# Re-timing the relative-bias skew writes and the second compression-weight load in the shared key/value stage before the second layer's first FFN

A Trainium2 kernel in Tile, reviewed for correctness before it was run.

## The reference

~~~python
import math
import numpy as np
import jax
import jax.numpy as jnp
from jax import lax
D_MODEL = 1024
BATCH = 1
SEQ = 512
DEPTH = 2
N_A_LAYERS = DEPTH // 2
N_B_LAYERS = DEPTH - N_A_LAYERS
DN_ALPHA = (2.0 * DEPTH) ** 0.25
DN_BETA = (8.0 * DEPTH) ** -0.25
LN_EPS = 1e-5
FFN_DIM = int(math.ceil(8 * D_MODEL / 3 / 256)) * 256
SGU_HIDDEN = 4 * D_MODEL
SGU_HALF = SGU_HIDDEN // 2
SGU_GROUPS = 8
SGU_GROUP_DIM = SGU_HALF // SGU_GROUPS
SGU_CHUNK = 128
N_HEADS = 16
N_KV_GROUPS = 4
HEADS_PER_GROUP = N_HEADS // N_KV_GROUPS
HEAD_DIM = D_MODEL // N_HEADS
CMP_LEN = 32
CMP_STRIDE = 16
PHI_HIDDEN = 256
SEL_LEN = 64
SEL_TOP_N = 8
N_LOCAL_BLOCKS = 2
WINDOW = 512
NSA_Q_BLOCK = 32
N_KV_SLOTS = 6
REL_BUCKETS = 32
REL_MAX_DIST = 128
NEG = -1e30
kernel_name = 'yoco_gmlp_nsa_macaron_deepnorm'
def layer_norm(x, g, b):
    xf = x.astype(jnp.float32)
    mu = jnp.mean(xf, axis=-1, keepdims=True)
    var = jnp.mean(jnp.square(xf - mu), axis=-1, keepdims=True)
    y = (xf - mu) * lax.rsqrt(var + LN_EPS)
    return (y * g.astype(jnp.float32) + b.astype(jnp.float32)).astype(x.dtype)
def post_norm(x, sub, g, b):
    return layer_norm(DN_ALPHA * x + sub, g, b)
def swiglu(x, w1, w3, w2):
    return (jax.nn.silu(x @ w1) * (x @ w3)) @ w2
def rel_bucket(dist):
    n = jnp.maximum(dist, 0)
    max_exact = REL_BUCKETS // 2
    nf = jnp.maximum(n, 1).astype(jnp.float32)
    large = max_exact + (jnp.log(nf / max_exact) / math.log(REL_MAX_DIST / max_exact)
                         * (REL_BUCKETS - max_exact)).astype(jnp.int32)
    return jnp.where(n < max_exact, n, jnp.minimum(large, REL_BUCKETS - 1))
def chunked_sgu_mixer(x, w_in, ln_g, ln_b, w_s, b_s, w_out):
    B, S, _ = x.shape
    z = jax.nn.gelu(x @ w_in, approximate=False)
    u, v = jnp.split(z, 2, axis=-1)
    v = layer_norm(v, ln_g, ln_b)
    n_chunks = S // SGU_CHUNK
    v = v.reshape(B, n_chunks, SGU_CHUNK, SGU_GROUPS, SGU_GROUP_DIM)
    causal = jnp.tril(jnp.ones((SGU_CHUNK, SGU_CHUNK), dtype=bool))
    w = jnp.where(causal[None], w_s, jnp.zeros_like(w_s))
    mixed = jnp.einsum('gts,bnsgc->bntgc', w, v) + b_s.T[None, None, :, :, None]
    return (u * mixed.reshape(B, S, SGU_HALF)) @ w_out
def compress(kv, pe, w1, b1, w2):
    B, S, G, Dh = kv.shape
    n_sub = CMP_LEN // CMP_STRIDE
    n_chunks = S // CMP_STRIDE
    n_cmp = n_chunks - n_sub + 1
    chunks = kv.reshape(B, n_chunks, CMP_STRIDE, G, Dh)
    blocks = jnp.concatenate([chunks[:, i:i + n_cmp] for i in range(n_sub)], axis=2)
    blocks = blocks + pe[None, None, :, None, :]
    flat = blocks.transpose(0, 1, 3, 2, 4).reshape(B, n_cmp, G, CMP_LEN * Dh)
    return jax.nn.gelu(flat @ w1 + b1, approximate=False) @ w2
def nsa_shared_kv(h, kv_w, cmp_pe, cmp_w1, cmp_b1, cmp_w2):
    B, S, _ = h.shape
    kv = (h @ kv_w).reshape(B, S, N_KV_SLOTS, N_KV_GROUPS, HEAD_DIM)
    k_cmp = compress(kv[:, :, 0], cmp_pe[0], cmp_w1[0], cmp_b1[0], cmp_w2[0])
    v_cmp = compress(kv[:, :, 1], cmp_pe[1], cmp_w1[1], cmp_b1[1], cmp_w2[1])
    n_sel = S // SEL_LEN
    k_sel = kv[:, :, 2].reshape(B, n_sel, SEL_LEN, N_KV_GROUPS, HEAD_DIM).transpose(0, 3, 1, 2, 4)
    v_sel = kv[:, :, 3].reshape(B, n_sel, SEL_LEN, N_KV_GROUPS, HEAD_DIM).transpose(0, 3, 1, 2, 4)
    pad = ((0, 0), (WINDOW, 0), (0, 0), (0, 0))
    k_win = jnp.pad(kv[:, :, 4], pad)
    v_win = jnp.pad(kv[:, :, 5], pad)
    return (k_cmp, v_cmp, k_sel, v_sel, k_win, v_win)
def masked_softmax(s, mask):
    p = jax.nn.softmax(jnp.where(mask, s, NEG), axis=-1)
    return jnp.where(mask, p, 0.0)
def cmp_to_sel_overlap(n_cmp, n_sel):
    i = np.arange(n_cmp)[:, None]
    j = np.arange(n_sel)[None, :]
    ov = (i * CMP_STRIDE < (j + 1) * SEL_LEN) & (i * CMP_STRIDE + CMP_LEN > j * SEL_LEN)
    return ov.astype(np.float32)
def nsa_mixer(h, shared, w_qg, w_o, rel_table):
    k_cmp, v_cmp, k_sel, v_sel, k_win, v_win = shared
    B, S, _ = h.shape
    G, HG, Dh, QB = N_KV_GROUPS, HEADS_PER_GROUP, HEAD_DIM, NSA_Q_BLOCK
    qg = h @ w_qg
    q = qg[..., :N_HEADS * Dh].reshape(B, S, G, HG, Dh) * (Dh ** -0.5)
    gates = jax.nn.sigmoid(qg[..., N_HEADS * Dh:]).reshape(B, S, G, HG, 3)
    n_qb = S // QB
    n_cmp = k_cmp.shape[1]
    n_sel = k_sel.shape[2]
    n_top = min(SEL_TOP_N, n_sel)
    overlap = jnp.asarray(cmp_to_sel_overlap(n_cmp, n_sel))
    cmp_end = jnp.arange(n_cmp, dtype=jnp.int32) * CMP_STRIDE + (CMP_LEN - 1)
    sel_ids = jnp.arange(n_sel, dtype=jnp.int32)
    b_idx = jnp.arange(B)[:, None, None]
    g_idx = jnp.arange(G)[None, :, None]
    g_idx4 = jnp.arange(G)[None, :, None, None]
    tbl_g = rel_table.reshape(REL_BUCKETS, G, HG)
    def head_bias(dist):
        return rel_table[rel_bucket(dist)].reshape(dist.shape + (G, HG)).transpose(2, 3, 0, 1).astype(jnp.float32)
    def block(args):
        q_b, g_b, q0 = args
        t = q0 + jnp.arange(QB, dtype=jnp.int32)
        dist_c = t[:, None] - cmp_end[None, :]
        mask_c = dist_c >= 0
        s_c = jnp.einsum('bqghd,bngd->bghqn', q_b, k_cmp).astype(jnp.float32) + head_bias(dist_c)
        p_c = masked_softmax(s_c, mask_c)
        o_c = jnp.einsum('bghqn,bngd->bqghd', p_c.astype(v_cmp.dtype), v_cmp)
        imp = jnp.einsum('bghqn,nj->bgqj', p_c, overlap)
        cur = t // SEL_LEN
        valid = sel_ids[None, :] <= cur[:, None]
        forced = valid & ((sel_ids[None, :] == 0) | (sel_ids[None, :] > cur[:, None] - N_LOCAL_BLOCKS))
        imp = jnp.where(forced, -NEG, jnp.where(valid, imp, NEG))
        _, idx = lax.top_k(imp, n_top)
        flat = idx.reshape(B, G, QB * n_top)
        k_g = k_sel[b_idx, g_idx, flat].reshape(B, G, QB, n_top * SEL_LEN, Dh)
        v_g = v_sel[b_idx, g_idx, flat].reshape(B, G, QB, n_top * SEL_LEN, Dh)
        pos = (idx[..., None] * SEL_LEN + jnp.arange(SEL_LEN, dtype=jnp.int32)).reshape(B, G, QB, n_top * SEL_LEN)
        dist_s = t[None, None, :, None] - pos
        mask_s = (dist_s >= 0)[:, :, None]
        bias_s = tbl_g[rel_bucket(dist_s), g_idx4].transpose(0, 1, 4, 2, 3).astype(jnp.float32)
        s_s = jnp.einsum('bqghd,bgqkd->bghqk', q_b, k_g).astype(jnp.float32) + bias_s
        p_s = masked_softmax(s_s, mask_s)
        o_s = jnp.einsum('bghqk,bgqkd->bqghd', p_s.astype(v_g.dtype), v_g)
        k_w = lax.dynamic_slice_in_dim(k_win, q0, WINDOW + QB, axis=1)
        v_w = lax.dynamic_slice_in_dim(v_win, q0, WINDOW + QB, axis=1)
        pos_w = q0 - WINDOW + jnp.arange(WINDOW + QB, dtype=jnp.int32)
        dist_w = t[:, None] - pos_w[None, :]
        mask_w = (dist_w >= 0) & (dist_w < WINDOW) & (pos_w[None, :] >= 0)
        s_w = jnp.einsum('bqghd,bkgd->bghqk', q_b, k_w).astype(jnp.float32) + head_bias(dist_w)
        p_w = masked_softmax(s_w, mask_w)
        o_w = jnp.einsum('bghqk,bkgd->bqghd', p_w.astype(v_w.dtype), v_w)
        return g_b[..., 0:1] * o_c + g_b[..., 1:2] * o_s + g_b[..., 2:3] * o_w
    q_blocks = q.reshape(B, n_qb, QB, G, HG, Dh).swapaxes(0, 1)
    g_blocks = gates.reshape(B, n_qb, QB, G, HG, 3).swapaxes(0, 1)
    starts = jnp.arange(n_qb, dtype=jnp.int32) * QB
    out = lax.map(block, (q_blocks, g_blocks, starts))
    out = out.swapaxes(0, 1).reshape(B, S, N_HEADS * Dh)
    return out @ w_o
def setup_inputs(seed: int = 0) -> dict:
    key = jax.random.key(seed)
    ks = jax.random.split(key, 24)
    f32 = jnp.float32
    def nrm(k, shape, scale):
        return jax.random.normal(k, shape, f32) * scale
    kv_scale = jnp.array([1.0, DN_BETA, 1.0, DN_BETA, 1.0, DN_BETA], f32)[None, :, None]
    kv_w = (nrm(ks[13], (D_MODEL, N_KV_SLOTS, N_KV_GROUPS * HEAD_DIM), D_MODEL ** -0.5) * kv_scale)
    return {
        'x': nrm(ks[0], (BATCH, SEQ, D_MODEL), 1.0),
        'rel_table': nrm(ks[1], (REL_BUCKETS, N_HEADS), 0.5),
        'ln_g': 1.0 + nrm(ks[2], (DEPTH, 3, D_MODEL), 0.05),
        'ln_b': nrm(ks[3], (DEPTH, 3, D_MODEL), 0.02),
        'ffn_w1': nrm(ks[4], (DEPTH, 2, D_MODEL, FFN_DIM), D_MODEL ** -0.5),
        'ffn_w3': nrm(ks[5], (DEPTH, 2, D_MODEL, FFN_DIM), D_MODEL ** -0.5),
        'ffn_w2': nrm(ks[6], (DEPTH, 2, FFN_DIM, D_MODEL), DN_BETA * FFN_DIM ** -0.5),
        'sgu_w_in': nrm(ks[7], (N_A_LAYERS, D_MODEL, SGU_HIDDEN), D_MODEL ** -0.5),
        'sgu_ln_g': 1.0 + nrm(ks[8], (N_A_LAYERS, SGU_HALF), 0.05),
        'sgu_ln_b': nrm(ks[9], (N_A_LAYERS, SGU_HALF), 0.02),
        'sgu_w_s': nrm(ks[10], (N_A_LAYERS, SGU_GROUPS, SGU_CHUNK, SGU_CHUNK), 0.05),
        'sgu_b_s': 1.0 + nrm(ks[11], (N_A_LAYERS, SGU_GROUPS, SGU_CHUNK), 0.05),
        'sgu_w_out': nrm(ks[12], (N_A_LAYERS, SGU_HALF, D_MODEL), DN_BETA * SGU_HALF ** -0.5),
        'kv_w': kv_w.reshape(D_MODEL, N_KV_SLOTS * N_KV_GROUPS * HEAD_DIM),
        'cmp_pe': nrm(ks[14], (2, CMP_LEN, HEAD_DIM), 0.5),
        'cmp_w1': nrm(ks[15], (2, CMP_LEN * HEAD_DIM, PHI_HIDDEN), (CMP_LEN * HEAD_DIM) ** -0.5),
        'cmp_b1': nrm(ks[16], (2, PHI_HIDDEN), 0.02),
        'cmp_w2': nrm(ks[17], (2, PHI_HIDDEN, HEAD_DIM), PHI_HIDDEN ** -0.5),
        'nsa_w_qg': nrm(ks[18], (N_B_LAYERS, D_MODEL, N_HEADS * HEAD_DIM + 3 * N_HEADS), D_MODEL ** -0.5),
        'nsa_w_o': nrm(ks[19], (N_B_LAYERS, N_HEADS * HEAD_DIM, D_MODEL), DN_BETA * (N_HEADS * HEAD_DIM) ** -0.5),
    }
def reference(x, rel_table, ln_g, ln_b, ffn_w1, ffn_w3, ffn_w2, sgu_w_in, sgu_ln_g, sgu_ln_b, sgu_w_s,
              sgu_b_s, sgu_w_out, kv_w, cmp_pe, cmp_w1, cmp_b1, cmp_w2, nsa_w_qg, nsa_w_o):
    h = x
    shared = None
    for layer in range(DEPTH):
        if layer == N_A_LAYERS:
            shared = nsa_shared_kv(h, kv_w, cmp_pe, cmp_w1, cmp_b1, cmp_w2)
        h = post_norm(h, 0.5 * swiglu(h, ffn_w1[layer, 0], ffn_w3[layer, 0], ffn_w2[layer, 0]),
                      ln_g[layer, 0], ln_b[layer, 0])
        if layer < N_A_LAYERS:
            a = layer
            mix = chunked_sgu_mixer(h, sgu_w_in[a], sgu_ln_g[a], sgu_ln_b[a], sgu_w_s[a], sgu_b_s[a], sgu_w_out[a])
        else:
            bl = layer - N_A_LAYERS
            mix = nsa_mixer(h, shared, nsa_w_qg[bl], nsa_w_o[bl], rel_table)
        h = post_norm(h, mix, ln_g[layer, 1], ln_b[layer, 1])
        h = post_norm(h, 0.5 * swiglu(h, ffn_w1[layer, 1], ffn_w3[layer, 1], ffn_w2[layer, 1]),
                      ln_g[layer, 2], ln_b[layer, 2])
    return h
_drawn_inputs = setup_inputs
def setup_inputs(seed=0):
    import zlib
    import numpy as np
    out = dict(_drawn_inputs(seed))
    spreads = {}
    factors = {'rel_table': 4.711,
     'sgu_ln_g': 21.43,
     'sgu_ln_b': 51.509,
     'sgu_b_s': 5.0,
     'cmp_b1': 24.036}
    for name, (base, spread) in spreads.items():
        noise = np.random.default_rng([zlib.crc32(name.encode()), seed]).standard_normal(out[name].shape)
        drawn = base * np.exp(spread * noise) if base else spread * noise
        out[name] = jnp.asarray(drawn.astype(out[name].dtype))
    for name, factor in factors.items():
        out[name] = (out[name] * factor).astype(out[name].dtype)
    return out
~~~

## The kernel before

This version passed the check below.

Parts that the change does not touch are left out, as marked.

~~~python
import itertools
import math
from contextlib import ExitStack
import concourse.bass as bass
import concourse.tile as tile
from concourse import mybir
from concourse.masks import make_identity
from concourse._compat import with_exitstack
F32 = mybir.dt.float32
F32R = mybir.dt.float32r
AF = mybir.ActivationFunctionType
ALU = mybir.AluOpType
PSUM = bass.MemoryType.PSUM
DRAM = bass.MemoryType.DRAM
P = 128
S = 512
D = 1024
NT = S // P
KD = D // P
FFN = 2816
NF = FFN // P
SGU_HALF = 2048
NSG = SGU_HALF // P
HEADS = 16
GROUPS = 4
HG = 4
DH = 64
NCMP = 31
PHI = 256
ALPHA = (2.0 * 2) ** 0.25
EPS = 1e-5
EPS_RES = EPS / (ALPHA * ALPHA)
NEG = -1e30
NREV = 640
NB = 5
NRAW = 3
NSUM = 4
NSLAB = 24
NPLAIN = 2
TAIL = 4
NLOC = 2
WARM = 10
LAG = 4
ORDER = ((0, 1, 3, 2), (0, 1, 3, 2), (0, 1, 3, 2), (0, 1, 2, 3))
FILL0 = (3, 3, 3, 3, 2, 2, 0, 0)
FILL = (2, 2, 2, 2, 2, 2, 2, 2)
TAGS = ("AA", "AA", "BB", "CD")
TURN = "BBD"
NK = 1
NU = 4
@with_exitstack
def trunk_kernel(
    ctx: ExitStack,
    tc: tile.TileContext,
    x_tok: bass.AP,
    x_feat: bass.AP,
    wall: bass.AP,
    lnp: bass.AP,
    sgu_ln: bass.AP,
    w_s: bass.AP,
    b_s: bass.AP,
    rel: bass.AP,
    onehot: bass.AP,
    cmp_w1: bass.AP,
    cmp_w2: bass.AP,
    cmp_pe: bass.AP,
    cmp_b1: bass.AP,
    out: bass.AP,
):
    nc = tc.nc
    pool = lambda name, bufs, **kw: ctx.enter_context(tc.tile_pool(name=name, bufs=bufs, **kw))
# ... lines 72 to 77 left out
    def bank(tag, name):
        return psum.tile([P, 512], F32, tag=tag, name=name, bufs={"A": 4, "B": 2, "C": 1, "D": 1}[tag])
    ident = const.tile([P, P], F32, name="ident")
    make_identity(nc, ident)
    half_neg = const.tile([P, 1], F32, name="half_neg")
    nc.vector.memset(half_neg, -0.5)
    x_sb = const.tile([P, NT, D], F32, name="x_sb")
    xhi = const.tile([P, 4, 4, 256], F32R, name="xhi")
    xlo = const.tile([P, 4, 4, 256], F32R, name="xlo")
    def slab(name):
        return slabs.tile([P, S], F32, tag="slab", name=name, bufs=NSLAB)
# ... lines 89 to 97 left out
    class Stream:
# ... lines 99 to 105 left out
        def loads_of(self, n, local=False, back=0):
            first = len(self.loads)
            at = self.unit - back
            for u in range(at, at + n):
                self.loads.append((u, 2 if local else self.flip))
                self.flip ^= not local
            self.unit = max(self.unit, at + n)
# ... lines 113 to 127 left out
        def load(self, n=None):
            while self.loaded < (n or len(self.loads)):
# ... lines 130 to 134 left out
                if kind == 2:
                    raw = self.sums_pool.tile([P, 1024], F32, tag="sum", name=f"raw{i}", bufs=NSUM)
                else:
                    raw = stream.tile([P, 1024], F32, tag=f"raw{kind}", name=f"raw{i}", bufs=NRAW)
                self.raws[i] = raw
                self.loaded += 1
                if i >= 4:
                    nc.sync.dma_start(raw, wall[u])
        def retire(self, i):
            del self.raws[i]
# ... lines 145 to 149 left out
        def prepare(self, i, hi, lo):
            kind, *of = self.jobs[i]
            u = of[0]
            if kind == "unit":
                if i < 4:
                    for k in range(2):
                        sl = slice(k * 512, k * 512 + 512)
                        split(hi[:, sl], lo[:, sl], self.raws[u][:, sl])
                        split_x(2 * i + k)
                else:
                    split(hi, lo, self.raws[u])
                self.retire(u)
# ... lines 162 to 171 left out
            elif kind == "sum24":
                a11, a12, a22, a21 = (half(self.raws[u + n], h) for n in range(2) for h in range(2))
                s31, s24 = self.spare.pop() if self.spare else self.new_sums()
                nc.vector.tensor_tensor(half(s31, 1), a22, a21, op=ALU.add)
                nc.vector.tensor_tensor(half(s24, 0), a11, half(s31, 1), op=ALU.add)
# ... lines 177 to 181 left out
            elif kind == "sum31":
                split(hi, lo, self.sums.pop(u))
            else:
                for h, j in enumerate(of):
                    split(half(hi, h), half(lo, h), half(self.raws[j + 1], 0))
                    self.retire(j + 1)
        def new_sums(self):
            return [self.sums_pool.tile([P, 1024], F32, tag="sum", name=f"sum{n}", bufs=NSUM) for n in (31, 24)]
        def pump(self, n=NB):
            while self.cut < len(self.jobs) and (self.cut in self.local or self.ring < n):
                i = self.cut
                self.load()
                if i in self.local:
                    src, bufs = self.local[i]
                else:
                    src, bufs = stream, NB
                    self.ring += 1
                hi = src.tile([P, 1024], F32R, tag="whi", name=f"whi{i}", bufs=bufs)
                lo = src.tile([P, 1024], F32R, tag="wlo", name=f"wlo{i}", bufs=bufs)
# ... lines 201 to 204 left out
        def take(self):
            i = self.taken
            self.taken += 1
            return self.units.pop(i)
        def free(self, n=1):
            for _ in range(n):
# ... lines 211 to 215 left out
    def three(ps, pairs, first, last):
        n = len(pairs)
        for i, ((ah, al), (bh, bl)) in enumerate(pairs):
            nc.tensor.matmul(ps, ah, bh, start=first and i == 0, stop=False)
            nc.tensor.matmul(ps, ah, bl, start=False, stop=False)
            nc.tensor.matmul(ps, al, bh, start=False, stop=last and i == n - 1)
    def feat(ps, w, c0=0, c1=S):
        hi = w[0].rearrange("p (k m) -> p k m", k=KD)
# ... lines 224 to 245 left out
    def rstd_of(var, eps):
        ve = small.tile([P, 1], F32, tag="ve", name="ve")
        nc.vector.tensor_scalar(ve, var, eps, None, op0=ALU.add)
        rs = small.tile([P, 1], F32, tag="rs", name="rs")
        nc.gpsimd.tensor_tensor(rs, ve, half_neg, op=ALU.pow)
        return rs
    def load_ln(src):
        gb = []
        for i in range(4):
            t = slab(f"gb{i}")
            nc.sync.dma_start(t, bass.AP(tensor=src.tensor, offset=src.offset + i * 512, ap=[[0, P], [1, 512]]))
            gb.append(t)
        return gb
    kept = {}
    def ln_tile(t, acc, c, gb, last, keep):
        st = small.tile([P, 2, 6], F32, tag="st", name="st")
# ... lines 262 to 266 left out
        mv = small.tile([P, 2], F32, tag="mv", name="mv")
        nc.vector.bn_aggr(mv, st)
        rs = rstd_of(mv[:, 1:2], EPS_RES)
        for h, sl in enumerate(halves):
            nc.vector.scalar_tensor_tensor(rr[h], rr[h], mv[:, 0:1], gb[h], op0=ALU.subtract, op1=ALU.mult)
            if last and t < NT - 1:
                nc.scalar.activation(rr[h], rr[h], AF.Copy, scale=rs)
                nc.gpsimd.tensor_tensor(x_sb[:, t, sl], rr[h], gb[2 + h], op=ALU.add)
            else:
                nc.vector.scalar_tensor_tensor(x_sb[:, t, sl], rr[h], rs, gb[2 + h], op0=ALU.mult, op1=ALU.add)
            if last:
                nc.sync.dma_start(out[t][:, sl], x_sb[:, t, sl])
        if last:
            return
        for h in range(2):
            pt = bank(TAGS[t][h], f"pt{t}{h}")
            for k in range(4):
                j = 4 * h + k
                nc.tensor.transpose(pt[:, k * P:(k + 1) * P], x_sb[:, t, j * P:(j + 1) * P], ident)
            src = pt.rearrange("p (k m) -> p k m", k=4)
            b, cs = h + 2 * (t // 2), slice((t % 2) * P, (t % 2) * P + P)
# ... lines 288 to 292 left out
    def down(n, rows, c, src, own=None, last=False, keep=False):
        acc = [[bank(TAGS[t][h], f"acc{t}{h}") for h in range(2)] for t in range(NT)]
        def step(t, j, a, w, halves=(0, 1)):
            s, e = j == 0, j == n - 1
            ahi, alo = a(t)
            for i, (st, mv) in enumerate(((ahi, w[0]), (ahi, w[1]), (alo, w[0]))):
                for h in halves:
                    nc.tensor.matmul(acc[t][h], st, mv[:, h * 512:(h + 1) * 512], start=s and i == 0,
                                     stop=e and i == 2)
        if own is not None:
# ... lines 303 to 327 left out
    def split_rows(pool, tiles, first):
        def rows(j):
            if j == 0:
                hi, lo = first
            else:
                hi = pool.tile([P, S], F32R, tag="shi", name="shi", bufs=TAIL + 2)
                lo = pool.tile([P, S], F32R, tag="slo", name="slo", bufs=TAIL + 2)
# ... lines 335 to 350 left out
    def combos(x, fp, own=False, later=False):
        new = lambda n: [fp.tile([P, 4, 256], F32R, tag=f"x{n}{h}", name=f"x{n}{h}", bufs=1) for h in ("hi", "lo")]
        t2, t1, t3 = new("t2"), new("t1"), new("t3")
        own4 = new("t4") if own else None
        t4, then = [], []
        for e in range(2):
# ... lines 357 to 371 left out
            if later:
                then.append(rest)
            else:
                rest()
            if not own:
                t4.append(lambda s4=s4, cs=cs: split(xhi[:, 2, :, cs], xlo[:, 2, :, cs], s4))
        return (t1, t2, t3, own4 or t4) + ((then,) if later else ())
    def double(x, out):
        first = [ws.take() for _ in range(2)]
# ... lines 381 to 387 left out
        def product(ps, w, b, start):
            for k in range(4):
                for i, (st, mv) in enumerate(((0, 0), (0, 1), (1, 0))):
                    nc.tensor.matmul(ps, w[st][:, k, :], b[mv][:, k, :], start=start and k == 0 and i == 0,
                                     stop=k == 3 and i == 2, skip_group_check=True)
        for s in range(2):
# ... lines 394 to 423 left out
    def ffn(idx, last=False, first=False, keep=False, before=None):
# ... lines 425 to 430 left out
        with tc.tile_pool(name=f"up{idx}", bufs=2, reuse_waits="tile") as fp:
            ws.sums_pool = fp
            ws.spare.append(ws.new_sums())
            if before:
                t1, t2, t3, t4 = before(fp)
            elif not first:
                pss = halves("pab")
                x32 = lambda b, e: kept.pop((b, e))
                t1, t2, t3, t4 = combos(x32, fp)
                gate(0, pss[0], pss[1])
                gate(1, pss[2], pss[3])
            else:
                x32 = lambda b, e: xf[:, 4 * (b % 2):4 * (b % 2) + 4, 256 * (b // 2) + e * P:256 * (b // 2) + e * P + P]
                pss = [bank(tag, "pab") for tag in "AACD"]
                for k in range(KD):
                    if k % 2 == 0:
                        w = [a.rearrange("p (k f m) -> p k f m", k=2, f=4) for a in ws.take()]
                    for f in range(4):
                        out = pss[f].rearrange("p (j n) -> p j n", j=2)
                        xk = feat_rows(xhi, k), feat_rows(xlo, k)
                        for i, (st, mv) in enumerate(((0, 0), (0, 1), (1, 0))):
                            nc.tensor.matmul(out, w[st][:, k % 2, f, :], xk[mv], start=k == 0 and i == 0,
                                             stop=k == KD - 1 and i == 2)
                    if k % 2:
                        ws.free()
                    if k == 1:
                        t1, t2, t3, t4, then = combos(x32, fp, later=True)
                    elif k == 5:
                        for f in then:
                            f()
                gate(0, pss[0], pss[1])
                gate(1, pss[2], pss[3])
            for f in t4:
                f()
            x = blocks_of(t1, t2, t3)
            if before:
                shared_k(x)
            def gated(_):
                tmp = fp.tile([P, 768], F32, tag="tmp", name="tmp", bufs=4)
                h = slab(f"h{len(hts)}")
                hts.append(h)
                def first_half(ps):
                    nc.scalar.activation(h[:, :256], ps, AF.Silu, scale=-1.0)
                    nc.vector.tensor_tensor(h, h, tmp[:, :512], op=ALU.mult)
                return (tmp[:, :512], tmp[:, 512:],
                        lambda: nc.scalar.activation(h[:, 256:], tmp[:, 512:], AF.Silu, scale=-1.0), first_half)
            while len(hts) < NF:
                double(x, gated)
                if first and len(hts) == 4:
                    for t in range(NT):
                        nc.sync.dma_start(x_sb[:, t, :], x_tok[t])
            ws.sums_pool = None
        with tc.tile_pool(name=f"dn{idx}", bufs=2, reuse_waits="tile") as fp:
            down(NF, split_rows(fp, hts, early_row(hts[0])), 0.5 / ALPHA, lnp[idx], fp, last, keep)
    def sgu(idx):
        us = [None] * NSG
        with tc.tile_pool(name="sgu", bufs=2, reuse_waits="tile") as sp:
            ws.sums_pool = sp
            for j, ps in enumerate(halves("pu")):
                us[j] = slab(f"u{j}")
                nc.scalar.activation(us[j], ps, AF.Gelu)
            t1, t2, t3, t4 = combos(lambda b, e: kept.pop((b, e)), sp, True)
            wst = sp.tile([P, 8, P], F32, tag="wst", name="wst", bufs=1)
            nc.sync.dma_start(wst, w_s)
            for g in range(8):
                nc.gpsimd.affine_select(wst[:, g, :], wst[:, g, :], pattern=[[1, P]], compare_op=ALU.is_ge,
                                        fill=0.0, base=0, channel_multiplier=-1)
            bst = sp.tile([P, 8, P], F32, tag="bst", name="bst", bufs=1)
            nc.sync.dma_start(bst, bass.AP(tensor=b_s.tensor, offset=b_s.offset, ap=[[0, P], [1, 8 * P]]))
            gb = sp.tile([P, 2, NSG], F32, tag="gb", name="gbf", bufs=1)
            nc.sync.dma_start(gb, sgu_ln)
            x = blocks_of(t1, t2, t3)
            x["t4"] = t4
            stats = sp.tile([P, NT, 4, 6], F32, tag="stats", name="stats", bufs=1)
            v = [[None] * NT for _ in range(4)]
            mvs = []
            def product(ps, b, start):
                w = [[a.rearrange("p (k c) -> p k c", k=2) for a in ws.take()] for _ in range(2)]
                for e in range(2):
                    for k in range(4):
                        cs = slice(e * P, e * P + P)
                        for i, (st, mv) in enumerate(((0, 0), (0, 1), (1, 0))):
                            nc.tensor.matmul(ps[e], b[st][:, k, cs], w[k // 2][mv][:, k % 2, :],
                                             start=start and k == 0 and i == 0, stop=k == 3 and i == 2,
                                             skip_group_check=True)
                ws.free(2)
            def new(c, t):
                v[c][t] = slab(f"v{c}{t}")
                return v[c][t]
            def done(c, t, src, scale=1.0):
# ... lines 521 to 553 left out
            ones = small.tile([P, P], F32, tag="ones", name="ones", bufs=1)
            nc.vector.memset(ones, 1.0)
            rw = [slab(f"rw{h}").rearrange("p (g t) -> p g t", g=4) for h in range(2)]
            for h in range(2):
                ps = bank("B", "prw")
                nc.tensor.matmul(ps, ones, wst[:, 4 * h:4 * h + 4, :].rearrange("p g t -> p (g t)"), start=True,
                                 stop=True)
                nc.scalar.activation(rw[h], ps.rearrange("p (g t) -> p g t", g=4), AF.Copy)
            for t in range(NT):
                mv = small.tile([P, 2], F32, tag="mvv", name="mvv", bufs=NT)
                nc.vector.bn_aggr(mv, stats[:, t, :, :])
                rs = rstd_of(mv[:, 1:2], EPS)
                nb = small.tile([P, 1], F32, tag="nb", name="nb", bufs=NT)
# ... lines 567 to 571 left out
            def mixed(j, m):
                g = j // 2
                ps = bank("B", "pm")
                for n in range(NT):
                    nc.tensor.matmul(ps[:, n * P:(n + 1) * P], v[j // 4][n][:, (j % 4) * P:(j % 4 + 1) * P],
                                     wst[:, g, :], start=True, stop=True)
                b = sp.tile([P, P], F32, tag="b", name="b")
# ... lines 579 to 584 left out
            def mix(j):
                m = mixed(j, sp.tile([P, S], F32, tag="m", name="m", bufs=1))
# ... lines 587 to 599 left out
                    return a, b[:, 256:], lambda: nc.scalar.activation(b[:, 256:], b[:, 256:], AF.Gelu,
                                                                       scale=-1.0), first_half
                double(x, out)
            normal(0)
            plain(4)
            plain(5)
            for j in range(4):
                mix(j)
            normal(1)
            pair(6)
            for j in range(4, 8):
                mix(j)
            normal(2)
            pair(10)
            normal(3)
            for j in range(8, NSG - 2):
                mix(j)
            first = early_row(us[0])
            ms = [mixed(j, slab("m")) for j in range(NSG - 2, NSG)]
            for j, m in zip(range(NSG - 2, NSG), ms):
                plain(j)
                nc.vector.tensor_tensor(us[j], us[j], m, op=ALU.mult)
            ws.sums_pool = None
        with tc.tile_pool(name="dnsgu", bufs=2, reuse_waits="tile") as sp:
            down(NSG, split_rows(sp, us, first), 1.0 / ALPHA, lnp[idx], sp, keep=True)
    v_dr = dram.tile([P, NT, 1024], F32, name="v_dr")
    k_dr = dram.tile([2, 2, 2, P, S], F32, name="k_dr")
    rev_dr = dram.tile([HEADS, NREV], F32, name="rev_dr")
    skew_dr = [dram.tile([P, NREV], F32, name=f"skew_dr{h}") for h in range(HEADS)]
    kc, vc = [], []
    def rel_bias(kp):
        rl = small.tile([32, HEADS], F32, tag="rl", name="rl", bufs=1)
        nc.sync.dma_start(rl, rel)
        oh = slab("oh")
        nc.sync.dma_start(oh[:32, :], onehot)
        ps = bank("A", "prel")
        nc.tensor.matmul(ps[:HEADS, :], rl, oh[:32, :], start=True, stop=True)
        rv = kp.tile([P, 768], F32, tag="tmp", name="rv", bufs=4)
        nc.vector.memset(rv[:HEADS, :NREV], NEG)
        nc.vector.tensor_copy(rv[:HEADS, :S], ps[:HEADS, :])
        nc.sync.dma_start(rev_dr[:, :], rv[:HEADS, :NREV])
        for h in range(HEADS):
            row = rev_dr[h:h + 1, :]
            nc.sync.dma_start(skew_dr[h][:, :],
                              bass.AP(tensor=row.tensor, offset=row.offset, ap=[[0, P], [1, NREV]]))
    def shared_v(kp):
        pe = small.tile([P, 2, 2, 16], F32, tag="pe", name="pe", bufs=1)
        nc.sync.dma_start(pe, cmp_pe)
        b1 = small.tile([P, 2, 2], F32, tag="b1", name="b1", bufs=1)
        nc.sync.dma_start(b1, cmp_b1)
        w2 = slab("w2").rearrange("p (a m c) -> p a m c", a=2, m=2)
        for kv in range(2):
            nc.sync.dma_start(w2[:, kv], cmp_w2[kv])
        pcs = halves("pc")
        fls = []
        for kv in range(2):
            fl = [slab("fl")[:, :4 * GROUPS * NCMP].rearrange("p (j g n) -> p j g n", j=4, g=GROUPS)
                  for _ in range(4)]
            fls.append(fl)
            for gp in range(2):
                ps = pcs[2 * kv + gp]
                for e in range(2):
                    r = slice(e * DH, e * DH + DH)
                    for par in range(2):
                        src = ps[r, :].rearrange("p (n j b) -> p b j n", j=8, b=2)[:, par]
                        o = slice(par * DH, par * DH + DH)
                        for q in range(4):
                            jh, js = q // 2, slice(4 * (q % 2), 4 * (q % 2) + 4)
                            nc.vector.tensor_tensor(
                                fl[q][o, :, 2 * gp + e, :], src[:, js, jh:jh + NCMP],
                                pe[r, kv, par, 4 * q:4 * q + 4].unsqueeze(2).to_broadcast([DH, 4, NCMP]),
                                op=ALU.add)
        sums = combos(lambda b, e: kept.pop((b, e)), kp)
        cws = {}
        def load_cw(kv):
            for q in range(4):
                for h in range(2):
                    cws[kv, q, h] = slab("cw")
                    nc.sync.dma_start(cws[kv, q, h], cmp_w1[kv, q][:, 512 * h:512 * h + 512])
        load_cw(0)
        pvs = [bank(tag, "pv") for tag in "BBCD"]
        for u in range(4):
            w = [a.rearrange("p (k m) -> p k m", k=2) for a in ws.take()]
            for t in range(NT):
                for k in range(2):
                    x = [feat_rows(a, 2 * u + k, t * P, (t + 1) * P) for a in (xhi, xlo)]
                    for i, (st, mv) in enumerate(((0, 0), (0, 1), (1, 0))):
                        nc.tensor.matmul(pvs[t], x[st], w[mv][:, k, :], start=u == k == i == 0,
                                         stop=u == 3 and k == 1 and i == 2)
            ws.free()
        rel_bias(kp)
        for t in range(NT):
            ps = pvs[t]
            for h in range(2):
                vv = slab("vv").bitcast(F32R).rearrange("p (c h d) -> p c h d", c=4, h=2)
                split(vv[:, :, 0, :], vv[:, :, 1, :],
                      ps[:, 256 * h:256 * h + 256].rearrange("p (c d) -> p c d", c=4))
                nc.sync.dma_start(v_dr[:, t, 512 * h:512 * h + 512],
                                  vv.rearrange("p c h d -> p (c h d)").bitcast(F32))
        load_cw(1)
        NC4 = GROUPS * NCMP
        for kv in range(2):
            pss = [bank("A", "ph") for _ in range(2)]
            for q in range(4):
                flat = fls[kv][q].rearrange("p j g n -> p j (g n)")
                for h in range(2):
                    cv = cws.pop((kv, q, h)).rearrange("p (j m) -> p j m", j=2)
                    for j in range(2):
                        for m in range(2):
                            nc.tensor.matmul(pss[m][:, :NC4], cv[:, j, m * P:(m + 1) * P], flat[:, 2 * h + j, :],
                                             start=q == h == j == 0, stop=q == 3 and h == j == 1)
            hid = []
            for m in range(2):
                hd = slab("hd")[:, :NC4]
                nc.scalar.activation(hd, pss[m][:, :NC4], AF.Gelu, bias=b1[:, kv, m:m + 1])
                hid.append(hd)
            compressed.append(lambda kv=kv, hid=hid: finish(kv, hid))
        def finish(kv, hid):
            ps = bank("CD"[kv], "pc2")
            if kv == 0:
                for m in range(2):
                    nc.tensor.matmul(ps[:, :NC4], w2[:, 0, m, :], hid[m], start=m == 0, stop=m == 1)
                pv = ps[:, :NC4].rearrange("p (g n) -> p g n", g=GROUPS)
                for d, c in ((slice(0, NCMP), slice(0, NCMP)), (slice(NCMP, 32), slice(NCMP - 1, NCMP))):
                    split(kc[0][:, :, d], kc[1][:, :, d], pv[:, :, c])
            else:
                for g in range(GROUPS):
                    for m in range(2):
                        nc.tensor.matmul(ps[:NCMP, g * DH:(g + 1) * DH], hid[m][:, g * NCMP:(g + 1) * NCMP],
                                         w2[:, 1, m, 0:DH], start=m == 0, stop=m == 1)
                split(vc[0][:NCMP, :, 0, :], vc[0][:NCMP, :, 1, :],
                      ps[:NCMP, :GROUPS * DH].rearrange("p (g d) -> p g d", g=GROUPS))
        return sums
    compressed = []
    def shared_k(x):
        def out(br):
            a, b = slab("ka"), slab("kb")
            def store(gp, parts):
                hi, lo = (slab(f"k{h}").bitcast(F32R) for h in ("hi", "lo"))
                for c, src in parts:
                    nc.scalar.activation(hi[:, c], src, AF.Copy, scale=-1.0 if gp else 1.0)
                    if gp:
                        nc.vector.scalar_tensor_tensor(lo[:, c], src, -1.0, hi[:, c].bitcast(F32), op0=ALU.mult,
                                                       op1=ALU.subtract)
                    else:
                        nc.vector.tensor_tensor(lo[:, c], src, hi[:, c].bitcast(F32), op=ALU.subtract)
                nc.sync.dma_start(k_dr[br, gp, 0], hi.bitcast(F32))
                nc.sync.dma_start(k_dr[br, gp, 1], lo.bitcast(F32))
            def first_half(ps):
                store(1, ((slice(0, 256), ps), (slice(256, 512), b[:, 256:])))
# ... lines 750 to 754 left out
    def nsa(idx):
        with tc.tile_pool(name="nsa", bufs=2, reuse_waits="tile") as ap:
            qs = [None] * HEADS
            def queries(j, ps):
                for e in range(2):
                    r, o = slice(e * DH, e * DH + DH), slice(DH - e * DH, P - e * DH)
                    q = ap.tile([P, S], F32R, tag="qs", name=f"qs{2 * j + e}", bufs=8)
# ... lines 762 to 774 left out
            for t in range(NT):
                nc.tensor.transpose(pg[:, t * P:(t + 1) * P], gt[:, t * P:(t + 1) * P], ident)
            gates = ap.tile([P, 3, HEADS, NT], F32, tag="gates", name="gates", bufs=1)
            nc.scalar.activation(gates.rearrange("p b h t -> p t h b"),
                                 pg.rearrange("p (t c) -> p t c", t=NT)[:, :, :3 * HEADS]
                                 .rearrange("p t (h b) -> p t h b", b=3), AF.Exp, scale=-1.0)
            nc.vector.tensor_scalar(gates, gates, 1.0, 1.0e37, op0=ALU.add, op1=ALU.min)
            nc.vector.reciprocal(gates, gates)
            nc.gpsimd.affine_select(gates[:, 0, :, 0], gates[:, 0, :, 0], pattern=[[0, HEADS]],
                                    compare_op=ALU.is_ge, fill=0.0, base=-31, channel_multiplier=1)
            queries(0, pss[1])
            queries(1, pss[2])
            env = {}
            def load_group(g):
                gp, r0 = g // 2, (g % 2) * DH
                ks, vt, ub = [], [], []
                for hh in range(HG):
                    u = ap.tile([P, S], F32, tag=f"u{hh}", name=f"u{hh}", bufs=1) if hh < 2 else slab("u")
                    sk = skew_dr[g * HG + hh][:, :]
                    nc.sync.dma_start(u, bass.AP(tensor=sk.tensor, offset=sk.offset + P - 1,
                                                 ap=[[NREV - 1, P], [1, S]]))
                    ub.append(u)
                for br in range(2):
                    kk = []
                    for hl in range(2):
                        k = ap.tile([P, 32 * (1 - br) + S], F32R, tag=f"k{br}{hl}", name=f"k{br}{hl}", bufs=NK)
                        if br == 0:
                            nc.gpsimd.tensor_copy(k[:, :32], kc[hl][:, g, :].bitcast(F32))
                        for half in range(2):
                            nc.sync.dma_start(k[half * DH:half * DH + DH, 32 * (1 - br):].bitcast(F32),
                                              k_dr[br, gp, hl, r0:r0 + DH, :])
                        kk.append(k)
                    ks.append(kk)
                    v = ap.tile([P, NT, P], F32R, tag=f"v{br}", name=f"v{br}", bufs=1)
                    c0 = (br * GROUPS + g) * P
                    nc.sync.dma_start(v.bitcast(F32), v_dr[:, :, c0:c0 + P])
                    vt.append(v)
                env[g] = ks, vt, ub
            def stats():
                return (small.tile([P, HG], F32, tag="mn", name="mn"), small.tile([P, HG], F32, tag="sm", name="sm"))
            def inverse(sm):
                rc = small.tile([P, HG], F32, tag="rc", name="rc")
                nc.vector.reciprocal(rc, sm)
                return rc
            def score(g, qt, br, store):
# ... lines 820 to 824 left out
                joint = cmp and 32 + nk <= S
                c0 = 32 if cmp else 0
                mn, sm = stats()
                per = S // nk
                pr, shared = [], []
                if cmp:
                    mnc, smc = stats()
                    pc = ap.tile([P, HG, 32], F32, tag="pc", name="pc", bufs=3)
                    if not joint:
                        psc = bank("A", "psc")
                def head(hh):
                    q = qs[g * HG + hh]
                    ps = bank("A", "pss")
                    for i in range(2):
                        k = ks[br - 1][i]
                        if joint:
                            nc.tensor.matmul(ps[:, :32 + nk], q[:, qc], k[:, :32 + nk], start=i == 0, stop=i == 1)
                        else:
                            nc.tensor.matmul(ps[:, :nk], q[:, qc], k[:, c0:c0 + nk], start=i == 0, stop=i == 1)
                            if cmp:
                                nc.tensor.matmul(psc[:, hh * 32:hh * 32 + 32], q[:, qc], k[:, :32],
                                                 start=i == 0, stop=i == 1)
                    if hh % per == 0:
                        shared.append(slab("p"))
                    p = shared[-1][:, hh % per * nk:(hh % per + 1) * nk]
                    m0 = 32 if joint else 0
                    nc.vector.tensor_tensor_reduce(
                        out=p[:, :nk], in0=ps[:, m0:m0 + nk], in1=ub[hh][:, S - nk:S], op0=ALU.add, op1=ALU.min,
                        scale=-1.0, scalar=3.0e38, accum_out=mn[:, hh:hh + 1])
                    nc.scalar.activation(p[:, :nk], p[:, :nk], AF.Exp, bias=mn[:, hh:hh + 1], scale=-1.0,
                                         accum_out=sm[:, hh:hh + 1])
                    pr.append(p)
                    if cmp:
                        src = ps[:, :ni] if joint else psc[:, hh * 32:hh * 32 + ni]
                        nc.vector.tensor_tensor_reduce(
                            out=pc[:, hh, :ni], in0=src, in1=ub[hh][:, j0:j0 + 16 * (ni - 1) + 1:16], op0=ALU.add,
                            op1=ALU.min, scale=-1.0, scalar=3.0e38, accum_out=mnc[:, hh:hh + 1])
                    if hh < HG - 1:
                        return
# ... lines 864 to 868 left out
                    if cmp:
# ... lines 870 to 874 left out
                        sc = small.tile([P, HG], F32, tag="sc", name="sc")
                        nc.gpsimd.tensor_tensor(sc, rc, gates[:, 0, g * HG:(g + 1) * HG, qt], op=ALU.mult)
                        nc.gpsimd.tensor_tensor(pc[:, :, :ni], pc[:, :, :ni],
                                                sc.unsqueeze(2).to_broadcast([P, HG, ni]), op=ALU.mult)
                    store[g, qt, br] = pr, pc if cmp else None
                return [lambda hh=hh: head(hh) for hh in range(HG)]
            po_of = {}
# ... lines 882 to 886 left out
            def flush(g, qt):
                po = po_of.pop((g, qt))
                qc = slice(qt * P, (qt + 1) * P)
                ol = slab("ol")[:DH, :]
                nc.scalar.activation(ol, po[DH:P, :], AF.Copy)
                o = ap.tile([P, 2, P], F32, tag="o", name="o", bufs=13)
# ... lines 893 to 901 left out
            def value(g, qt, br, store):
                if br == 1:
                    po_of[g, qt] = bank("C", "po")
                po = po_of[g, qt]
                pr, pc = store.pop((g, qt, br))
                ni = 8 * qt + 7
                pts = {}
                def turn(kb):
                    n = ni if kb < 0 else P
                    pt = bank(next(turns), "pt")
                    for hh in range(HG):
                        src = pc[:, hh, :n] if kb < 0 else pr[hh][:, kb * P:(kb + 1) * P]
                        nc.tensor.transpose(pt[:n, hh * P:(hh + 1) * P], src, ident)
                    th = ap.tile([P, S], F32R, tag="th", name="th")
                    tl = ap.tile([P, S], F32R, tag="tl", name="tl")
                    split(th[:n, :], tl[:n, :], pt[:n, :])
                    pts[kb] = th[:n, :], tl[:n, :]
                def add(kb):
                    first, last = br == 1 and kb < 0, br == 2 and kb == qt
                    th, tl = pts.pop(kb)
                    v = vc[0][:ni, g].rearrange("p h d -> p (h d)") if kb < 0 else env[g][1][br - 1][:, kb, :]
                    nc.tensor.matmul(po, v, th, start=first, stop=False)
                    nc.tensor.matmul(po, v, tl, start=False, stop=last)
                    if last:
                        flush(g, qt)
                lo = -1 if br == 1 else 0
                steps = [lambda: turn(lo)]
                steps += [lambda kb=kb: (turn(kb), add(kb - 1)) for kb in range(lo + 1, qt + 1)]
# ... lines 930 to 944 left out
            def merge(*lists):
                order = sorted(((i + 0.5) / len(l), li, i) for li, l in enumerate(lists) for i in range(len(l)))
                for _, li, i in order:
                    lists[li][i]()
# ... lines 949 to 951 left out
            for g in range(GROUPS - 1):
                steps = fill(2 * g + 2) + fill(2 * g + 3)
                at = 0
                for i in range(8):
                    n = (FILL0 if g == 0 else FILL)[i]
                    filler[8 * g + i] = steps[at:at + n]
                    at += n
            load_group(0)
            for i in range(len(blocks) + LAG):
                lists = []
                if i < len(blocks):
                    lists.append(score(*blocks[i], store))
                if i >= LAG:
# ... lines 965 to 976 left out
    for _ in range(WARM):
        nc.tensor.matmul(idle, zero[:, :P], zero, start=True, stop=True)
    plan_ffn()
    plan_sgu()
# ... lines 981 to 988 left out
    def split_x(k):
        hi, lo, src = feat_rows(xhi, k), feat_rows(xlo, k), xf[:, k, :].rearrange("p (j n) -> p j n", j=2)
        if k:
            split(hi, lo, src)
        else:
            nc.vector.tensor_copy(hi, src)
            nc.vector.tensor_tensor(lo, src, hi.bitcast(F32), op=ALU.subtract)
    for k in range(KD):
        sl = slice(k % 2 * 512, k % 2 * 512 + 512)
        if k == 0:
            nc.scalar.dma_start(xf[:, k, :], x_feat[k])
        nc.sync.dma_start(ws.raws[k // 2][:, sl], wall[k // 2][:, sl])
        if k:
            nc.sync.dma_start(xf[:, k, :], x_feat[k])
    ws.pump()
    ffn(0, first=True, keep=True)
# ... lines 1005 to 1007 left out
    kc.extend(kvc.tile([P, GROUPS, 32], F32R, name=f"kc{i}") for i in range(2))
    vc.append(kvc.tile([P, GROUPS, 2, DH], F32R, name="vc"))
    ffn(3, before=shared_v)
    nsa(4)
    ffn(5, last=True)
# ... lines 1013 to 1021 left out
def _layout(i):
# ... lines 1023 to 1041 left out
    qg = i["nsa_w_qg"][0]
    gate = np.concatenate([qg[:, D:], np.zeros((D, P - 3 * HEADS), np.float32)], 1)
    w_in = i["sgu_w_in"][0]
    units = []
# ... lines 1046 to 1080 left out
def kernel(**inputs):
# ... lines 1082 to 1086 left out
    for name, a in _layout({k: np.asarray(v) for k, v in inputs.items()}).items():
        a = np.ascontiguousarray(a)
        arrays[f"in_{name}_dram"] = a
        args.append(nc.dram_tensor(f"in_{name}_dram", a.shape, mybir.dt.from_np(a.dtype), kind="ExternalInput").ap())
    args.append(nc.dram_tensor("out_0_dram", (NT, P, D), F32, kind="ExternalOutput").ap())
# ... lines 1092 to 1096 left out
~~~

## The change

The change takes the sixteen large broadcast writes that fill `skew_dr` out of `rel_bias` and spreads them through the following FFN, two per `double` call, so that they stop crowding the DMA queues while the shared values and compressed keys are being made. The space this opens is used to issue the second set of compression weights earlier, with `load_cw(1)` ahead of `rel_bias` and the value stores. The arithmetic is unchanged; only the order in which transfers are issued moves.

~~~diff
--- before.py
+++ after.py
@@ -473,10 +473,13 @@
                     nc.scalar.activation(h[:, :256], ps, AF.Silu, scale=-1.0)
                     nc.vector.tensor_tensor(h, h, tmp[:, :512], op=ALU.mult)
                 return (tmp[:, :512], tmp[:, 512:],
                         lambda: nc.scalar.activation(h[:, 256:], tmp[:, 512:], AF.Silu, scale=-1.0), first_half)
+            heads = list(range(HEADS)) if before else []
             while len(hts) < NF:
                 double(x, gated)
+                for _ in range(min(2, len(heads))):
+                    skew(heads.pop(0))
                 if first and len(hts) == 4:
                     for t in range(NT):
                         nc.sync.dma_start(x_sb[:, t, :], x_tok[t])
             ws.sums_pool = None
@@ -637,12 +640,11 @@
         rv = kp.tile([P, 768], F32, tag="tmp", name="rv", bufs=4)
         nc.vector.memset(rv[:HEADS, :NREV], NEG)
         nc.vector.tensor_copy(rv[:HEADS, :S], ps[:HEADS, :])
         nc.sync.dma_start(rev_dr[:, :], rv[:HEADS, :NREV])
-        for h in range(HEADS):
-            row = rev_dr[h:h + 1, :]
-            nc.sync.dma_start(skew_dr[h][:, :],
-                              bass.AP(tensor=row.tensor, offset=row.offset, ap=[[0, P], [1, NREV]]))
+    def skew(h):
+        row = rev_dr[h:h + 1, :]
+        nc.sync.dma_start(skew_dr[h][:, :], bass.AP(tensor=row.tensor, offset=row.offset, ap=[[0, P], [1, NREV]]))
     def shared_v(kp):
         pe = small.tile([P, 2, 2, 16], F32, tag="pe", name="pe", bufs=1)
         nc.sync.dma_start(pe, cmp_pe)
         b1 = small.tile([P, 2, 2], F32, tag="b1", name="b1", bufs=1)
@@ -686,8 +688,9 @@
                     for i, (st, mv) in enumerate(((0, 0), (0, 1), (1, 0))):
                         nc.tensor.matmul(pvs[t], x[st], w[mv][:, k, :], start=u == k == i == 0,
                                          stop=u == 3 and k == 1 and i == 2)
             ws.free()
+        load_cw(1)
         rel_bias(kp)
         for t in range(NT):
             ps = pvs[t]
             for h in range(2):
@@ -695,9 +698,8 @@
                 split(vv[:, :, 0, :], vv[:, :, 1, :],
                       ps[:, 256 * h:256 * h + 256].rearrange("p (c d) -> p c d", c=4))
                 nc.sync.dma_start(v_dr[:, t, 512 * h:512 * h + 512],
                                   vv.rearrange("p c h d -> p (c h d)").bitcast(F32))
-        load_cw(1)
         NC4 = GROUPS * NCMP
         for kv in range(2):
             pss = [bank("A", "ph") for _ in range(2)]
             for q in range(4):
~~~

## The check

The check is the build for the chip, then a run in the instruction-level simulator with its race detector on. The run must end, and the outputs must be finite and agree with the reference within bounds. The ways it can end:

A. it passes
B. a data race: two accesses to the same memory (SBUF, PSUM or DRAM) that nothing orders, a PSUM bank conflict among them
C. a semaphore race: a wait that different increments can meet, or an increment or clear that is not ordered with a wait and can change what the wait sees
D. deadlock or hang: instructions wait on each other for ever, whether the build finds the cycle, the simulator stops, or the run times out
E. NaN or inf turns up in an output or on the way
F. wrong values: finite, but they differ from the reference by more than the check allows
G. a read of memory that was never written or still holds another tile's data, or an access out of bounds
H. the build refuses the kernel: no space, an operand or instruction that the hardware rules do not allow, or a check of the builder such as low-precision accumulation
I. the chip stops the program with an error

## The review, before the run

**Skew writes in the FFN loop.** `heads` is filled only when `before` is set, so only `ffn(3, before=shared_v)` calls `skew`. `gated` appends one tile and `double` runs two outputs, so 22 tiles take 11 trips. Two heads per trip finish all 16 after trip 8. `skew` is a closure bound before the first `ffn` call runs. Safe.

**DRAM ordering.** `rev_dr` is written once in `rel_bias`, earlier in the program than every `skew`. `skew_dr[h]` is read only in `load_group` inside `nsa(4)`. The hand-built access patterns are those of the passing version, so dependency tracking is unchanged. Safe.

**`rv` and `tmp`.** They share tag `tmp` with 4 slots. `rv` is now released after one DMA to `rev_dr`, as before. Safe.

**Numerics, shapes, dtypes.** No operand changed. Every `cws` entry is loaded before its matmul and popped once.

**Slab slots: the doubtful place.** Tag `slab` has `NSLAB = 24` slots. A slot is taken at first write, and first writes within a tag keep program order. Tiles that `shared_v` holds when it reaches the moved `load_cw(1)`:

- `w2`: 1. It is read only in `finish`, which needs `hid`, so it stays live throughout.
- `fl`: 4 per `kv`, two `kv`: 8. They are read only by the `ph` matmuls.
- `cw` from `load_cw(0)`: 4 × 2 = 8. They are read only by the `kv = 0` `ph` matmuls.

That is 17, even if every `kept` tile and every temporary of `combos` has been released. At most 7 slots remain, and `load_cw(1)` wants 8, for a total of 25. The eighth `cw` tile must wait for an `fl` or `cw` tile of `kv = 0` to be released, so for matmuls into `pss = [bank("A", "ph") ...]`.

In the old order this wait was harmless. `oh` was slab 18 and `prel` had already been issued. The `vv` tiles were released by their stores. The late `cw` loads could then wait while the `kv = 0` matmuls ran and freed slots.

In the new order `rel_bias` comes after the eight loads. `oh = slab("oh")` is first written behind the eighth `cw` in the slab order. `ps = bank("A", "prel")` is first written by `nc.tensor.matmul(ps[:HEADS, :], rl, oh[:32, :], ...)`, which needs `oh`. The `ph` banks share tag `A` and come after `prel` in that tag's order. The chain closes:

1. `cw[1,3,1]` waits for a slab that a `kv = 0` `ph` matmul frees.
2. The first `ph` bank waits for `prel` to be written first.
3. `prel` waits for `oh`.
4. `oh` waits its turn behind `cw[1,3,1]`.

Reordering other ready work does not help. No reader of `w2`, `fl` or the first `cw` set can run without a `ph` bank. The `vv` tiles are also queued behind `oh`, so they release nothing. Four slots in tag `A` do not help either, because the obstacle is order and not count. Any slab that `combos` still holds only tightens it.

**PSUM otherwise.** `pvs` sits on B, B, C, D and is drained by the `vv` splits, which are stuck behind the same slab queue. `finish` needs C and D later, which adds a consequence and not a way out.

**Races and semaphores.** Tile generates all waits, and the change adds no manual ordering.

The least trust belongs to `load_cw(1)` placed before `rel_bias(kp)`. The slot cycle should be reported while the kernel is built.

A 13%, B 2%, C 1%, D 79%, E 1%, F 1%, G 1%, H 2%, I 0%.

Forecast: D.

## The result

The version deadlocked.

~~~text
DeadlockException: Deadlock detected!
Tile raw199_10489 (needed by I-10490, InstDMACopy from kernel.py::142) is waiting for a slot of tag 'raw1' of pool 'stream' (bufs=3); all of that tag's slots are held by raw193_9749, raw195_9939, raw197_9999.
Tile q0_10419 (needed by I-10453, InstMatmult from kernel.py::391) is waiting for a slot of tag 'B' of pool 'psum' (bufs=2); all of that tag's slots are held by pv_10151, pv_10152.
Tile whi271_10479 (needed by I-10481, InstActivation from kernel.py::96) is waiting for a slot of tag 'whi' of pool 'stream' (bufs=5); all of that tag's slots are held by whi266_10025, whi267_10179, whi268_10207, whi269_10241, whi270_10275.
Tile r0_10421 (needed by I-10521, InstMatmult from kernel.py::391) is waiting for a slot of tag 'C' of pool 'psum' (bufs=1); all of that tag's slots are held by pv_10153.
Tile cw_10293 (needed by I-10294, InstDMACopy from kernel.py::680) is waiting for a slot of tag 'slab' of pool 'slabs' (bufs=24); all of that tag's slots are held by cw_10135, cw_10137, cw_10139, cw_10141, cw_10143, cw_10145, cw_10147, cw_10149, cw_10279, cw_10281, cw_10283, cw_10285, cw_10287, cw_10289, cw_10291, fl_10029, fl_10030, fl_10031, fl_10032, fl_10065, fl_10066, fl_10067, fl_10068, w2_9808.
Tile raw202_10617 (needed by I-10618, InstDMACopy from kernel.py::142) is waiting for a slot of tag 'raw0' of pool 'stream' (bufs=3); all of that tag's slots are held by raw196_9969, raw198_10215, raw200_10491.
If the tiles on a line above must be live at the same time, raise bufs= for their tag or give some of them another tag.
  line 1094, in kernel: with tile.TileContext(nc) as tc:
~~~

## The repair

A later version passed the same check. Against the failing version:

~~~diff
--- before.py
+++ after.py
@@ -683,28 +683,28 @@
         for u in range(4):
             w = [a.rearrange("p (k m) -> p k m", k=2) for a in ws.take()]
             for t in range(NT):
                 for k in range(2):
                     x = [feat_rows(a, 2 * u + k, t * P, (t + 1) * P) for a in (xhi, xlo)]
                     for i, (st, mv) in enumerate(((0, 0), (0, 1), (1, 0))):
                         nc.tensor.matmul(pvs[t], x[st], w[mv][:, k, :], start=u == k == i == 0,
                                          stop=u == 3 and k == 1 and i == 2)
             ws.free()
-        load_cw(1)
         rel_bias(kp)
         for t in range(NT):
             ps = pvs[t]
             for h in range(2):
                 vv = slab("vv").bitcast(F32R).rearrange("p (c h d) -> p c h d", c=4, h=2)
                 split(vv[:, :, 0, :], vv[:, :, 1, :],
                       ps[:, 256 * h:256 * h + 256].rearrange("p (c d) -> p c d", c=4))
                 nc.sync.dma_start(v_dr[:, t, 512 * h:512 * h + 512],
                                   vv.rearrange("p c h d -> p (c h d)").bitcast(F32))
+        load_cw(1)
         NC4 = GROUPS * NCMP
         for kv in range(2):
             pss = [bank("A", "ph") for _ in range(2)]
             for q in range(4):
                 flat = fls[kv][q].rearrange("p j g n -> p j (g n)")
                 for h in range(2):
                     cv = cws.pop((kv, q, h)).rearrange("p (j m) -> p j m", j=2)
                     for j in range(2):
                         for m in range(2):
~~~

## Which parts matter

Each of these was run through the same check:

- only the part of the repair at lines 702 to 702 (from `NC4 = GROUPS * NCMP`) of the failing version: passed the check

## Why

**The fault.** It lies in the position of `load_cw(1)` ahead of `rel_bias(kp)`, together with `NSLAB = 24`. A slot goes to a tile at its first write, and first writes within one tag keep code order.

**The count.** The tool lists 24 holders of tag `slab`:

- `w2_9808`: 1 tile
- `fl_10029` to `fl_10068`: 8 tiles
- `cw_10135` to `cw_10149`: 8 tiles, from `load_cw(0)`
- `cw_10279` to `cw_10291`: 7 tiles, from `load_cw(1)`

The waiter is `cw_10293`, at the DMA in `load_cw`. Counting `for q in range(4)` with `for h in range(2)` inside, it is the eighth tile of the second set, `cws[1, 3, 1]`.

**The cycle.** In code order the waiter comes first. Then come `oh = slab("oh")`, `ps = bank("A", "prel")`, the `vv` tiles, and then `pss = [bank("A", "ph") ...]`. The holders were all written before the waiter, but their last readers stand after it.

1. The `fl` and `cw` tiles are read only by the `ph` matmuls. `w2` is read in `finish`, which needs `hid`, and `hid` is made from `ph`.
2. In tag `A` the `ph` banks are first written after `prel`.
3. The `prel` matmul reads `oh[:32, :]`.
4. `oh` is behind `cw_10293` in the slab order.

So the eighth `cw` waits for readers that stand behind `oh`, and `oh` waits for the eighth `cw`.

**The other tool lines.** These follow from the same stop. The `vv` tiles are also behind `cw_10293`, so the splits that drain `pvs` cannot run. `pv_10151` and `pv_10152` keep tag `B`, and `pv_10153` keeps `C`. `q0_10419` and `r0_10421`, matmul outputs that come later in the code, wait for those banks. The entries for `whi271_10479`, `raw199_10489` and `raw202_10617` are the weight stream filling up behind products that cannot start.

**The repair.** It takes `load_cw(1)` out from before `rel_bias` and puts it after the `vv` loop. Then `oh` takes its slab, `prel` is written, and the `vv` tiles pass through before the second set queues. The eighth `cw` may still wait, but the `kv = 0` matmuls can now run and free slots. This cures the cycle, because it restores the order in which the earlier version passed.

**The part that was run alone.** It adds only the later call, so `load_cw(1)` runs twice, and it passed. The second call overwrites every `cws[1, q, h]`, so the early tiles have no reader; only their own loads touch them, and their slots come free when those loads are done. That shows the early loads did harm because their tiles were held until the `kv = 1` matmuls. Removing the early call is still worthwhile: it saves eight transfers of 128 × 512 × 4 bytes, 2 MiB in all, that nothing reads. The removal alone was not run; by the code, `cws.pop((kv, q, h))` would then find no entry for `kv = 1`.

**Unrelated lines.** The `skew` function, the `heads` list and the two calls per `double` stay in the version that passed.

**Not settled.** The report names neither `oh`, `prel` nor `ph`; those links come from the code and the tag-order rule. One more slab would not do: 17 + 8 = 25 are held, so `oh` needs a 26th. Raising `NSLAB` to 26, or placing `load_cw(1)` between `rel_bias(kp)` and the `vv` loop, is not run, and the SBUF room for more slabs is not shown.

## On a chip

Nothing reaches a chip: the exception is raised in the build, at `with tile.TileContext(nc) as tc:`, so no program exists to run. A program written by hand with the same waits would hang, since the Trainium skill's page "Debugging Trainium Hangs" gives an unsatisfiable set of dependencies or semaphore waits as a cause of kernel hangs.

## The review in hindsight

The review was right, in both the letter and the cause. The deciding step was the count of slabs still live at the moved call: "At most 7 slots remain, and `load_cw(1)` wants 8, for a total of 25." The tool's list of 24 holders matches it tile for tile. It also shows that nothing from `combos` was still held, which the review had left open and taken as the best case.

A shortage alone would not have decided the case, because the old order was short as well. The review went on to ask who could free a slot, and found the link through a second tag: "The first `ph` bank waits for `prel` to be written first." It also said that the four slots of tag `A` do not help, "because the obstacle is order and not count".

It cleared the `skew` rewrite, and the version that passed keeps it. It foresaw that `pvs` would stay undrained. It looked for the consequence in `finish`, while the report shows it at the `q0` and `r0` matmuls, which changes nothing in the verdict. No real flaw shows.

## What to carry to other kernels

When a load is moved earlier, count the slots of its tag that are live at the new place, and include every tile whose last reader comes later. Whether or not the load itself fits, list what now queues behind it in that tag, and check whether any of it must run before a slot can be freed; here 25 slots would hold the load and leave none for `oh`. Follow that chain through other tags, since a PSUM bank that is first written in code order can close a cycle that the slab count alone does not show. A duplicate load that makes a deadlock vanish can do so because its first tiles have no readers, so ask which tiles are really held before keeping it.
